# Mixer tail: placement and ordering of the delta-rule value preparation (`bv`, `ce`, `xv`) relative to the spatial-gating block

A Trainium2 kernel in Tile, reviewed for correctness before it was run.

## The reference

~~~python
import jax, jax.numpy as jnp
from jax import lax
import numpy as np
D_MODEL = 1024
BATCH = 1
SEQ = 256
DEPTH = 2
N_AB_LAYERS = (DEPTH + 1) // 2
N_C_LAYERS = DEPTH // 2
DN_HEADS = 4
DN_HEAD_DIM = 128
DN_KEY = DN_HEADS * DN_HEAD_DIM
DN_VAL = DN_HEADS * DN_HEAD_DIM
DN_CONV = 4
DN_CHUNK = 64
SG_GROUPS = 4
SG_GROUP_DIM = 128
SG_WIDTH = SG_GROUPS * SG_GROUP_DIM
SG_CHUNK = 128
POOL_WINDOWS = (2, 4, 8, 16)
POOL_GROUP_DIM = D_MODEL // len(POOL_WINDOWS)
D_FF = 2816
NORM_EPS = 1e-6
MIX_WIDTH = DN_VAL + SG_WIDTH
PROJ_SIZES = (DN_KEY, DN_KEY, DN_VAL, DN_VAL, DN_HEADS, DN_HEADS, SG_WIDTH, SG_WIDTH)
IN_PROJ = int(sum(PROJ_SIZES))
SPLIT_POINTS = tuple(int(s) for s in np.cumsum(PROJ_SIZES)[:-1])
QKV_WIDTH = 2 * DN_KEY + DN_VAL
kernel_name = "hybrid_deltanet_sgmlp_pool_macaron"
def _rmsnorm(x, w):
    xf = x.astype(jnp.float32)
    y = xf * lax.rsqrt(jnp.mean(xf * xf, axis=-1, keepdims=True) + NORM_EPS)
    return (y * w.astype(jnp.float32)).astype(x.dtype)
def _l2norm(x):
    return x * lax.rsqrt(jnp.sum(x * x, axis=-1, keepdims=True) + NORM_EPS)
def _swiglu(h, w_in, w_out):
    gate, up = jnp.split(h @ w_in, 2, axis=-1)
    return (jax.nn.silu(gate) * up) @ w_out
def _causal_dwconv(x, w):
    c = x.shape[-1]
    return lax.conv_general_dilated(
        x, w[:, None, :].astype(x.dtype), window_strides=(1,), padding=[(w.shape[0] - 1, 0)],
        dimension_numbers=("NWC", "WIO", "NWC"), feature_group_count=c)
def _gated_delta_rule(q, k, v, g, beta):
    bsz, t, h, dk = q.shape
    dv = v.shape[-1]
    n, c = t // DN_CHUNK, DN_CHUNK
    def chunk(a):
        return jnp.moveaxis(a.reshape((bsz, n, c, h) + a.shape[3:]), 3, 1)
    q = chunk(_l2norm(q) * dk ** -0.5)
    k = chunk(_l2norm(k))
    v = chunk(v)
    beta = chunk(beta)
    g = jnp.cumsum(chunk(g), axis=-1)
    causal = jnp.tril(jnp.ones((c, c), dtype=bool))
    strict = jnp.tril(jnp.ones((c, c), dtype=bool), k=-1)
    diff = g[..., :, None] - g[..., None, :]
    decay = jnp.where(causal, jnp.exp(jnp.where(causal, diff, 0.0)), 0.0)
    k_beta = k * beta[..., None]
    lower = jnp.where(strict, jnp.einsum('bhncd,bhnsd->bhncs', k_beta, k) * decay, 0.0)
    eye = jnp.eye(c, dtype=q.dtype)
    rhs = jnp.concatenate([v * beta[..., None], k_beta * jnp.exp(g)[..., None]], axis=-1)
    sol = lax.linalg.triangular_solve(eye + lower, rhs, left_side=True, lower=True, unit_diagonal=True)
    u, w = sol[..., :dv], sol[..., dv:]
    attn = jnp.einsum('bhncd,bhnsd->bhncs', q, k) * decay
    q_dec = q * jnp.exp(g)[..., None]
    g_last = g[..., -1]
    k_tail = k * jnp.exp(g_last[..., None] - g)[..., None]
    def step(state, inp):
        q_i, w_i, u_i, a_i, k_i, gl_i = inp
        v_new = u_i - jnp.einsum('bhck,bhkv->bhcv', w_i, state)
        o_i = jnp.einsum('bhck,bhkv->bhcv', q_i, state) + jnp.einsum('bhcs,bhsv->bhcv', a_i, v_new)
        state = state * jnp.exp(gl_i)[..., None, None] + jnp.einsum('bhck,bhcv->bhkv', k_i, v_new)
        return state, o_i
    xs = tuple(jnp.moveaxis(a, 2, 0) for a in (q_dec, w, u, attn, k_tail, g_last))
    state0 = jnp.zeros((bsz, h, dk, dv), q.dtype)
    _, o = lax.scan(step, state0, xs)
    return jnp.transpose(o, (1, 0, 3, 2, 4)).reshape(bsz, t, h, dv)
def _hybrid_ab_mixer(h, w_in, conv_w, a_log, dt_bias, dn_norm, sg_norm, sg_w, sg_b, w_out):
    bsz, t, _ = h.shape
    q, k, v, z, b, a, su, sv = jnp.split(h @ w_in, SPLIT_POINTS, axis=-1)
    qkv = jax.nn.silu(_causal_dwconv(jnp.concatenate([q, k, v], axis=-1), conv_w)).astype(jnp.float32)
    q, k, v = jnp.split(qkv, (DN_KEY, 2 * DN_KEY), axis=-1)
    q = q.reshape(bsz, t, DN_HEADS, DN_HEAD_DIM)
    k = k.reshape(bsz, t, DN_HEADS, DN_HEAD_DIM)
    v = v.reshape(bsz, t, DN_HEADS, DN_HEAD_DIM)
    beta = jax.nn.sigmoid(b.astype(jnp.float32))
    g = -jnp.exp(a_log.astype(jnp.float32)) * jax.nn.softplus(a.astype(jnp.float32) + dt_bias.astype(jnp.float32))
    o = _gated_delta_rule(q, k, v, g, beta)
    zf = z.astype(jnp.float32).reshape(bsz, t, DN_HEADS, DN_HEAD_DIM)
    o = _rmsnorm(o, dn_norm) * jax.nn.silu(zf)
    o_a = o.reshape(bsz, t, DN_VAL).astype(h.dtype)
    su = jax.nn.gelu(su, approximate=False).reshape(bsz, t, SG_GROUPS, SG_GROUP_DIM)
    sv = _rmsnorm(jax.nn.gelu(sv, approximate=False).reshape(bsz, t, SG_GROUPS, SG_GROUP_DIM), sg_norm)
    sv = sv.reshape(bsz, t // SG_CHUNK, SG_CHUNK, SG_GROUPS, SG_GROUP_DIM)
    tri = jnp.tril(jnp.ones((SG_CHUNK, SG_CHUNK), dtype=bool))
    w_s = jnp.where(tri, sg_w, 0.0).astype(sv.dtype)
    mixed = jnp.einsum('gts,bnsgc->bntgc', w_s, sv) + jnp.transpose(sg_b)[:, :, None].astype(sv.dtype)
    o_b = (su * mixed.reshape(bsz, t, SG_GROUPS, SG_GROUP_DIM)).reshape(bsz, t, SG_WIDTH)
    return jnp.concatenate([o_a, o_b], axis=-1) @ w_out
def _pool_mixer(h, pool_w, pool_scale):
    t = h.shape[1]
    hf = h.astype(jnp.float32)
    csum = jnp.cumsum(hf, axis=1)
    pos = jnp.arange(1, t + 1)
    outs = []
    for gi, win in enumerate(POOL_WINDOWS):
        sl = slice(gi * POOL_GROUP_DIM, (gi + 1) * POOL_GROUP_DIM)
        cs = csum[..., sl]
        lag = jnp.pad(cs[:, :-win], ((0, 0), (win, 0), (0, 0)))
        count = jnp.minimum(pos, win).astype(jnp.float32)[None, :, None]
        pooled = ((cs - lag) / count - hf[..., sl]).astype(h.dtype)
        outs.append(pooled @ pool_w[gi])
    return jnp.concatenate(outs, axis=-1) * pool_scale
def setup_inputs(seed: int = 0) -> dict:
    key = jax.random.key(seed)
    ks = jax.random.split(key, 24)
    f32 = jnp.float32
    nrm = lambda k, s, sc: jax.random.normal(k, s, f32) * sc
    gain = lambda k, s: 1.0 + 0.02 * jax.random.normal(k, s, f32)
    x = jax.random.normal(ks[0], (BATCH, SEQ, D_MODEL), f32)
    ffn_norm1 = gain(ks[1], (DEPTH, D_MODEL))
    ffn1_w_in = nrm(ks[2], (DEPTH, D_MODEL, 2 * D_FF), D_MODEL ** -0.5)
    ffn1_w_out = nrm(ks[3], (DEPTH, D_FF, D_MODEL), D_FF ** -0.5)
    mix_norm = gain(ks[4], (DEPTH, D_MODEL))
    ffn_norm2 = gain(ks[5], (DEPTH, D_MODEL))
    ffn2_w_in = nrm(ks[6], (DEPTH, D_MODEL, 2 * D_FF), D_MODEL ** -0.5)
    ffn2_w_out = nrm(ks[7], (DEPTH, D_FF, D_MODEL), D_FF ** -0.5)
    ab_w_in = nrm(ks[8], (N_AB_LAYERS, D_MODEL, IN_PROJ), D_MODEL ** -0.5)
    dn_conv_w = nrm(ks[9], (N_AB_LAYERS, DN_CONV, QKV_WIDTH), DN_CONV ** -0.5)
    dn_a_log = jnp.log(jax.random.uniform(ks[10], (N_AB_LAYERS, DN_HEADS), f32, 1.0, 16.0))
    dt = jnp.exp(jax.random.uniform(ks[11], (N_AB_LAYERS, DN_HEADS), f32, np.log(1e-3), np.log(1e-1)))
    dn_dt_bias = dt + jnp.log(-jnp.expm1(-dt))
    dn_out_norm = gain(ks[12], (N_AB_LAYERS, DN_HEAD_DIM))
    sg_norm = gain(ks[13], (N_AB_LAYERS, SG_GROUPS, SG_GROUP_DIM))
    sg_w = nrm(ks[14], (N_AB_LAYERS, SG_GROUPS, SG_CHUNK, SG_CHUNK), SG_CHUNK ** -0.5)
    sg_b = 1.0 + 0.1 * jax.random.normal(ks[15], (N_AB_LAYERS, SG_GROUPS, SG_CHUNK), f32)
    ab_w_out = nrm(ks[16], (N_AB_LAYERS, MIX_WIDTH, D_MODEL), MIX_WIDTH ** -0.5)
    pool_w = nrm(ks[17], (N_C_LAYERS, len(POOL_WINDOWS), POOL_GROUP_DIM, POOL_GROUP_DIM), POOL_GROUP_DIM ** -0.5)
    pool_scale = gain(ks[18], (N_C_LAYERS, D_MODEL))
    final_norm = gain(ks[19], (D_MODEL,))
    return {"x": x, "ffn_norm1": ffn_norm1, "ffn1_w_in": ffn1_w_in, "ffn1_w_out": ffn1_w_out,
            "mix_norm": mix_norm, "ffn_norm2": ffn_norm2, "ffn2_w_in": ffn2_w_in, "ffn2_w_out": ffn2_w_out,
            "ab_w_in": ab_w_in, "dn_conv_w": dn_conv_w, "dn_a_log": dn_a_log, "dn_dt_bias": dn_dt_bias,
            "dn_out_norm": dn_out_norm, "sg_norm": sg_norm, "sg_w": sg_w, "sg_b": sg_b, "ab_w_out": ab_w_out,
            "pool_w": pool_w, "pool_scale": pool_scale, "final_norm": final_norm}
def reference(x, ffn_norm1, ffn1_w_in, ffn1_w_out, mix_norm, ffn_norm2, ffn2_w_in, ffn2_w_out,
              ab_w_in, dn_conv_w, dn_a_log, dn_dt_bias, dn_out_norm, sg_norm, sg_w, sg_b, ab_w_out,
              pool_w, pool_scale, final_norm):
    for l in range(DEPTH):
        x = x + 0.5 * _swiglu(_rmsnorm(x, ffn_norm1[l]), ffn1_w_in[l], ffn1_w_out[l])
        h = _rmsnorm(x, mix_norm[l])
        i = l // 2
        if l % 2 == 0:
            x = x + _hybrid_ab_mixer(h, ab_w_in[i], dn_conv_w[i], dn_a_log[i], dn_dt_bias[i], dn_out_norm[i],
                                     sg_norm[i], sg_w[i], sg_b[i], ab_w_out[i])
        else:
            x = x + _pool_mixer(h, pool_w[i], pool_scale[i])
        x = x + 0.5 * _swiglu(_rmsnorm(x, ffn_norm2[l]), ffn2_w_in[l], ffn2_w_out[l])
    return _rmsnorm(x, final_norm)
_first_inputs = setup_inputs
def setup_inputs(seed=0):
    import zlib
    import numpy as np
    out = dict(_first_inputs(seed))
    spreads = {}
    factors = {'ffn_norm1': 4.562,
     'mix_norm': 2.858,
     'ffn_norm2': 34.618,
     'dn_out_norm': 98.31,
     'sg_norm': 135.019,
     'pool_scale': 98.797,
     'final_norm': 22.647,
     'sg_b': 17.476}
    for name, (base, spread) in spreads.items():
        noise = np.random.default_rng([zlib.crc32(name.encode()), seed]).standard_normal(out[name].shape)
        drawn = base * np.exp(spread * noise) if base else spread * noise
        out[name] = __import__('jax').numpy.asarray(drawn.astype(out[name].dtype))
    for name, factor in factors.items():
        out[name] = (out[name] * factor).astype(out[name].dtype)
    return out
_drawn_inputs = setup_inputs
def setup_inputs(seed=0):
    import zlib
    import numpy as np
    out = dict(_drawn_inputs(seed))
    spreads = {}
    factors = {'sg_norm': 2.702, 'sg_b': 2.706, 'pool_scale': 5.314, 'final_norm': 2.838}
    for name, (base, spread) in spreads.items():
        noise = np.random.default_rng([zlib.crc32(name.encode()), seed]).standard_normal(out[name].shape)
        drawn = base * np.exp(spread * noise) if base else spread * noise
        out[name] = __import__('jax').numpy.asarray(drawn.astype(out[name].dtype))
    for name, factor in factors.items():
        out[name] = (out[name] * factor).astype(out[name].dtype)
    return out
~~~

## The kernel before

This version deadlocked:

~~~text
DeadlockException: Deadlock detected!
Tile hi_3875 (needed by I-3877, InstTensorCopy from kernel.py::165) is waiting for a slot of tag 'hi' (without tag= or offset=, a tile's tag is its name) of pool 'base' (bufs=4); all of that tag's slots are held by hi_3633, hi_3696, hi_3704, hi_3863.
Tile raw_4082 (needed by I-4083, InstDMACopy from kernel.py::188) is waiting for a slot of tag 'raw' (without tag= or offset=, a tile's tag is its name) of pool 'base' (bufs=3); all of that tag's slots are held by raw_3873, raw_3941, raw_3998.
If the tiles on a line above must be live at the same time, raise bufs= for their tag or give some of them another tag.
  line 855, in kernel: with tile.TileContext(nc) as tc:
~~~

Parts that the change does not touch are left out, as marked.

~~~python
from contextlib import ExitStack
import numpy as np
import concourse.bass as bass
import concourse.tile as tile
from concourse import mybir
from concourse._compat import with_exitstack
F32 = mybir.dt.float32
F32R = mybir.dt.float32r
AF = mybir.ActivationFunctionType
ALU = mybir.AluOpType
PSUM = bass.MemoryType.PSUM
P = 128
D = 1024
KD = D // P
T = 256
DFF = 2816
NF = DFF // P
H = 4
DK = 128
EPS = 1e-6
LINE = 32
HALF = LINE // 2
WIDE = 2048
RAW_BUFS, SPLIT_BUFS = 3, 4
NEG = -1e30
WINS = (2, 4, 8, 16)
LEVELS = (1, 2, 4, 8, 16, 32, 64)
MIX_CHUNKS = (("ba", 260), ("sv", 512), ("k", 512), ("v", 512), ("q", 512), ("z", 260), ("su", 512))
BY_CHANNEL = ("l0a", "l0b", "l1a")
# ... lines 30 to 40 left out
def weight_units():
    units = []
    def ffn(name):
        for f in range(NF):
            units.append((name, "pair", f, "", 2 * KD * P))
        if name in BY_CHANNEL:
            for d in range(KD):
                for h in range(2):
                    units.append((name, "outt", d, h, NF // 2 * P))
                if name == "l1a" and d == 2:
                    units.append(("pool", "w", 0, "", 8 * 256))
        else:
            for u in range(NF // 2):
                units.append((name, "out", u, "", 2 * D))
    ffn("l0a")
    for n, w in MIX_CHUNKS:
        for h in range(2):
            units.append(("mix", "in", n, h, KD // 2 * w))
    for u in range(4):
        units.append(("mix", "out", u, "", 2 * D))
    ffn("l0b")
    ffn("l1a")
    ffn("l1b")
    return units
OUT_ORDER = (4, 5, 6, 7, 0, 1, 2, 3)
def pack_weights(a):
# ... lines 67 to 71 left out
    for name, kind, c, part, n in weight_units():
# ... lines 73 to 91 left out
        assert b.shape == (P, n)
        blocks.append(np.ascontiguousarray(b).reshape(-1))
    return np.concatenate(blocks)
def block_masks():
    i = np.arange(P)
    return np.concatenate([i[:, None] // s == (i[None] // s) ^ 1 for s in LEVELS], 1)
def constants():
    i = np.arange(P)
    s, t = i[:, None], i[None]
    ident = np.eye(P)
    triu = s <= t
    negu = np.where(t >= s, 0.0, NEG)
# ... lines 104 to 106 left out
    for w in WINS:
        inside = (t - s >= 0) & (t - s < w)
        first = inside / np.minimum(t + 1, w) - ident
        later = inside / w - ident
        tail = ((t[:, :16] + P - s >= 0) & (t[:, :16] + P - s < w)) / w
        bands += [first, tail, later]
    f = lambda x: np.ascontiguousarray(x, np.float32)
    return f(ident), f(np.concatenate([mix, block_masks()], 1)), f(np.concatenate(bands, 1))
MIXC = (3 + len(LEVELS)) * P
G_COL = {"l0a": 0, "mix": 8, "l0b": 16, "l1a": 24, "pool": 32, "l1b": 40}
CONV_COL, DNN_COL, SGB_COL, ALOG_COL, DT_COL, PSC_COL, NPRM = 48, 96, 97, 101, 109, 117, 125
def pack_params(a):
    cols = np.empty((P, NPRM), np.float32)
    for name, (src, l) in {"l0a": ("ffn_norm1", 0), "mix": ("mix_norm", 0), "l0b": ("ffn_norm2", 0),
                           "l1a": ("ffn_norm1", 1), "pool": ("mix_norm", 1), "l1b": ("ffn_norm2", 1)}.items():
        cols[:, G_COL[name]:G_COL[name] + KD] = a[src][l].reshape(KD, P).T
    cols[:, CONV_COL:CONV_COL + 48] = a["dn_conv_w"][0].reshape(4, 12, P).transpose(2, 1, 0).reshape(P, 48)
# ... lines 124 to 131 left out
def trunk(ctx: ExitStack, tc: tile.TileContext, x_in, xt_in, wts, prm_in, ident_in, mixc_in, band_in,
          sgw_in, sgn_in, pscale_in, fin_in, out):
    nc = tc.nc
    pe, dve, act, pool = nc.tensor, nc.vector, nc.scalar, nc.gpsimd
    base = ctx.enter_context(tc.tile_pool(name="base", bufs=1))
    def row(tag):
        return base.tile([P, LINE], F32, tag=tag, name=tag, bufs=2)
    def gap(of, name="gap", n=HALF):
        of.tile([P, n], F32, name=name)
    mhalf = base.tile([P, LINE], F32, name="mhalf")
# ... lines 142 to 144 left out
    ps = ctx.enter_context(tc.tile_pool(name="ps", bufs=1, space=PSUM))
    prm = base.tile([P, P], F32, name="prm")
    nc.scalar.dma_start(out=prm[:, :NPRM], in_=prm_in)
    act.preload_act_table_set("silu_and_others")
    def bank():
        return ps.tile([P, 512], F32, tag="mm", name="mm", bufs=4)
    def chain(t):
        return ps.tile([P, 512], F32, tag=f"acc{t}", name=f"acc{t}", bufs=2)
    xth = base.tile([P, KD, 2, P], F32R, name="xth")
    xtl = base.tile([P, KD, 2, P], F32R, name="xtl")
    xt = base.tile([P, KD, 2, P], F32, name="xt")
    ident = base.tile([P, P], F32, name="ident")
    ones = base.tile([P, P], F32, name="ones")
    pool.memset(ones, 1.0)
    pool.memset(mhalf, -0.5)
    junk = base.tile([P, 512], mybir.dt.bfloat16, name="junk")
    def power(out, in_):
        pool.tensor_tensor(out=out, in0=in_, in1=mhalf[:, :in_.shape[1]], op=ALU.pow)
    def split(hi, lo, src, gain=None):
        if gain is None:
# ... lines 165 to 173 left out
    def load_next():
        u = len(loaded)
        n = units[u][-1]
        raw = base.tile([P, WIDE], F32, tag="raw", name="raw", bufs=RAW_BUFS)
        loaded.append(raw)
        src = wts[int(offsets[u]):int(offsets[u]) + P * n].rearrange("(p n) -> p n", p=P)
        if u == 0:
# ... lines 181 to 190 left out
    def split_next(pieces=2):
# ... lines 192 to 196 left out
        streamed = kind == "out" and name != "mix" or c in ("ba", "sv", "z", "su")
        if name == "pool":
            hi, lo = special["pool"]
        else:
            parts = [base.tile([P, WIDE + LINE], F32R, tag=n, name=n, bufs=SPLIT_BUFS) for n in ("hi", "lo")]
            hi, lo = (a[:, HALF * streamed:HALF * streamed + WIDE] for a in parts)
        if u == 0:
            gap(base, "gap2")
            pieces = 4
        divided.append((hi, lo))
        if n == 4 * 260:
            raw, hi, lo = (a.rearrange("p (k c) -> p k c", k=4) for a in (raw, hi, lo))
# ... lines 209 to 232 left out
    def transposed(src, t, b):
        return [pe.transpose(out=b[:, i * P:(i + 1) * P], in_=src[:, i * P:(i + 1) * P], identity=ident) for i in range(4)][0]
    def products(b, pairs, start, stop):
        n = len(pairs)
# ... lines 237 to 258 left out
    class Norm:
# ... lines 260 to 262 left out
        def add(self, k):
            sq = base.tile([P, T], F32, tag="sq", name="sq", bufs=2)
# ... lines 265 to 271 left out
        def means(self):
            b = chain(0)
            parts = (self.sum, self.last) if self.apart else (self.sum,)
            for t in range(2):
# ... lines 276 to 284 left out
        def spread(self):
            rd = base.tile([P, 2, P], F32, tag="rd", name="rd", bufs=1)
            dve.tensor_tensor(out=rd, in0=ident.unsqueeze(1).broadcast_to([P, 2, P]),
                              in1=self.r2.unsqueeze(2).broadcast_to([P, 2, P]), op=ALU.mult)
            b = chain(1)
            pe.matmul(out=b[:, :T], lhsT=ones, rhs=rd.rearrange("p t c -> p (t c)"), start=True, stop=True)
            self.rb = base.tile([P, T], F32, tag="rb", name="rb", bufs=2)
# ... lines 292 to 298 left out
    def ffn(name, norm, after, fill=None):
        with tc.tile_pool(name="ffn_" + name, bufs=1) as fp:
# ... lines 301 to 304 left out
            hh = fp.tile([P, NF, 2, P], F32R, name="hh")
            hl = fp.tile([P, NF, 2, P], F32R, name="hl")
# ... lines 307 to 311 left out
            for f in range(NF):
# ... lines 313 to 332 left out
                if fill and f in fill:
                    fill[f]()
                waiting.append((f, gate, up))
                if f < 2:
                    continue
                todo, waiting = waiting, []
                for g, gate, up in todo:
                    sg = fp.tile([P, T], F32, tag="sg", name="sg", bufs=2)
                    dve.tensor_tensor(out=sg, in0=gate, in1=norm.rb, op=ALU.mult)
                    act.activation(out=sg, in_=sg, func=AF.Silu)
                    hid = fp.tile([P, T], F32, tag="hid", name="hid", bufs=2)
                    dve.tensor_tensor(out=hid, in0=up, in1=sg, op=ALU.mult)
                    split(all_tokens(hh, g), all_tokens(hl, g), hid)
            if name in BY_CHANNEL:
                for d in range(KD):
                    acc = chain(d % 2)[:, :T]
                    for h in range(2):
                        ahead = 1 if name == "l1a" and d == KD - 1 and h else 2
# ... lines 351 to 354 left out
                    y = fp.tile([P, T], F32, tag="y", name="y", bufs=2)
# ... lines 356 to 359 left out
            else:
                rh = fp.tile([P, LINE], F32, name="rh")
# ... lines 362 to 364 left out
    def out_by_token(name, tile_of, nu, scales, after, held=2):
        acc = [[chain(t) for _ in range(2)] for t in range(2)]
        def some(k, w, t, n, first, last):
            ah, al = tile_of(k, t)
# ... lines 369 to 395 left out
    def constants_in():
        for n, ap, shape in (("mixc", mixc_in, [P, MIXC]), ("sgn", sgn_in.partition_broadcast(P), [P, 512]),
                             ("sgw", sgw_in, [P, H, P])):
            consts[n] = consts["pool"].tile(shape, F32, name=n)
            nc.sync.dma_start(out=consts[n], in_=ap)
        pool.tensor_tensor(out=consts["sgw"], in0=consts["sgw"], in1=consts["mixc"][:, :P].unsqueeze(1).broadcast_to([P, H, P]),
                           op=ALU.mult)
    norm = Norm()
# ... lines 404 to 412 left out
    special["first"] = first
    special[3] = lambda: nc.sync.dma_start(out=ident, in_=ident_in)
    special[6] = constants_in
    with tc.tile_pool(name="start", bufs=1) as sp:
        warm = sp.tile([P, 256], F32, name="warm")
        pool.memset(warm, 0.0)
        b = bank()
        for _ in range(6):
# ... lines 421 to 426 left out
    with tc.tile_pool(name="consts", bufs=1) as consts["pool"]:
# ... lines 428 to 430 left out
    with tc.tile_pool(name="pl", bufs=1) as pp:
        band = pp.tile([P, 4, 2 * P + 16], F32, name="band")
        nc.sync.dma_start(out=band, in_=band_in.rearrange("p (g c) -> p g c", g=4))
        xw = pp.tile([P, 2, D], F32, name="xw")
        special["pool"] = [pp.tile([P, WIDE], F32R, name=n) for n in ("ph", "pl")]
        sums = []
        def group(g, ks):
            if g == 0 and not sums:
                special["w"] = blocks_of(take("pool", "w"), 256, 0, KD)
                sums.extend([[bank() for _ in range(2)] for _ in range(2)])
            c = slice(g % 2 * 256, g % 2 * 256 + 256)
# ... lines 442 to 447 left out
        band_r = pp.tile([P, 4, 2 * P + 16], F32, name="band_r")
        ends = (0, P + 16, 2 * P + 16)
        def pool_input(d):
            if d < KD - 1:
                channel_done(norms[4], d, G_COL["pool"])
                if d == 2:
                    group(0, (0, 1))
# ... lines 455 to 457 left out
            for g in range(4):
                for t in range(2):
# ... lines 460 to 462 left out
                    else:
                        act.activation(out=band_r[:, g, c], in_=band[:, g, c], func=AF.Copy, scale=norms[4].r[t])
            x_split(d, G_COL["pool"])
            group(1, (2, 3))
            group(2, (4, 5))
# ... lines 468 to 486 left out
    x_pool = ctx.enter_context(tc.tile_pool(name="x", bufs=1))
    x = x_pool.tile([P, 2, D], F32, name="x")
    def by_token(t, half):
        def f():
            b = chain(t)
            for i in range(4):
                pe.transpose(out=b[:, i * P:(i + 1) * P], in_=xt[:, 4 * half + i, t, :], identity=ident)
            act.copy(out=x[:, t, half * 512:(half + 1) * 512], in_=b)
        return f
    fin_pool = ctx.enter_context(tc.tile_pool(name="fin", bufs=1))
    fin = fin_pool.tile([P, D], F32, name="fin")
    nc.sync.dma_start(out=fin, in_=fin_in.partition_broadcast(P))
    sums = [fin_pool.tile([P, LINE], F32, name=f"ss{t}") for t in range(2)]
    outs = [fin_pool.tile([P, D], F32, name=f"o{t}") for t in range(2)]
    def final(t, j, c, last):
# ... lines 502 to 508 left out
        r = fin_pool.tile([P, LINE], F32, tag="rp", name="rp", bufs=2)[:, 0:1]
# ... lines 510 to 516 left out
def mixer(tc, e):
    nc = tc.nc
    pe, dve, act, pool = nc.tensor, nc.vector, nc.scalar, nc.gpsimd
    bank, take, project, products_t, power = e["bank"], e["take"], e["project"], e["products_t"], e["power"]
    prm, ident, junk, ones, x_all = e["prm"], e["ident"], e["junk"], e["ones"], e["x_all"]
    chain, consts, blocks_of = e["chain"], e["consts"], e["blocks_of"]
    split, transposed, xt = e["split"], e["transposed"], e["xt"]
    norm, after = e["norms"][1], e["to_channel"](e["norms"][2], "l0b")
# ... lines 525 to 527 left out
    with tc.tile_pool(name="mx", bufs=1) as mp:
        def small(n, name):
            return mp.tile([P, n], F32, tag=name, name=name)
        def heads(name, bufs=1):
            return mp.tile([P, H, P], F32, tag=name, name=name, bufs=bufs)
        def wide(name="wide", dtype=F32):
            return mp.tile([P, H, T + 8], dtype, tag="wide", name=name, bufs=2)
        def flat(a):
            return a.rearrange("p h t -> p (h t)")[:, :1024]
        def per_head(s, n=P):
            return s.unsqueeze(2).broadcast_to([P, s.shape[1], n])
        wides = [wide(), wide()]
        sv = mp.tile([P, 2, 512], F32, tag="sv", name="sv")
        sgl = mp.tile([P, 4, 2, P], F32R, name="sgl")
        mixc, sgn, ws = consts["mixc"], consts["sgn"], consts["sgw"]
        triu, negu, negl = (mixc[:, i * P:(i + 1) * P] for i in range(3))
        masks = [mixc[:, i * P:(i + 1) * P].unsqueeze(1).broadcast_to([P, 2, P]) for i in range(3, 3 + len(LEVELS))]
        zs = mp.tile([P, 2, 512], F32, name="zs")
        ba = mp.tile([P, 2, 8], F32, name="ba")
        banks = project(260, load(260), True)
        norm.means()
        norm.spread()
        r, rb = norm.r, norm.rb
        for t in range(2):
            dve.tensor_scalar(out=ba[:, t, :], in0=banks[t][:, :8], scalar1=r[t], scalar2=None, op0=ALU.mult)
            act.activation(out=zs[:, t, :252], in_=banks[t][:, 8:260], func=AF.Silu, scale=r[t])
        def th(s):
            return s.rearrange("p (t h) -> p t h", t=2)
        beta, zz, ea, nab = small(8, "beta"), small(8, "zz"), small(8, "ea"), small(8, "nab")
        act.activation(out=th(beta), in_=ba[:, :, 0:4], func=AF.Exp, scale=-1.0)
        act.activation(out=ea, in_=prm[:, ALOG_COL:ALOG_COL + 8], func=AF.Exp)
        dve.tensor_tensor(out=th(zz), in0=ba[:, :, 4:8], in1=th(prm[:, DT_COL:DT_COL + 8]), op=ALU.add)
        dve.scalar_tensor_tensor(out=nab, in0=zz, scalar=-1.0, in1=zz, op0=ALU.mult, op1=ALU.min)
        en, s1, s2, q1 = small(8, "en"), small(8, "s1"), small(8, "s2"), small(8, "q1")
        act.activation(out=en, in_=nab, func=AF.Exp)
        dve.tensor_scalar(out=beta, in0=beta, scalar1=1.0, scalar2=None, op0=ALU.add)
        dve.reciprocal(out=beta, in_=beta)
        dve.tensor_scalar(out=s1, in0=en, scalar1=2.0, scalar2=None, op0=ALU.add)
        dve.reciprocal(out=s1, in_=s1)
        dve.tensor_tensor(out=s1, in0=s1, in1=en, op=ALU.mult)
        dve.tensor_tensor(out=s2, in0=s1, in1=s1, op=ALU.mult)
        dve.tensor_scalar(out=q1, in0=s2, scalar1=1.0 / 17, scalar2=None, op0=ALU.mult)
        for n in (15, 13, 11, 9, 7, 5, 3):
            dve.scalar_tensor_tensor(out=q1, in0=q1, scalar=1.0 / n, in1=s2, op0=ALU.add, op1=ALU.mult)
        dve.scalar_tensor_tensor(out=q1, in0=q1, scalar=1.0, in1=s1, op0=ALU.add, op1=ALU.mult)
        dve.tensor_scalar(out=q1, in0=q1, scalar1=2.0, scalar2=None, op0=ALU.mult)
        dve.scalar_tensor_tensor(out=q1, in0=zz, scalar=0.0, in1=q1, op0=ALU.max, op1=ALU.add)
        graw = small(8, "graw")
        dve.scalar_tensor_tensor(out=graw, in0=q1, scalar=-1.0, in1=ea, op0=ALU.mult, op1=ALU.mult)
        gcs, egc = small(8, "gcs"), small(8, "egc")
        b = chain(0)
        pe.matmul(out=b[:, :8], lhsT=triu, rhs=graw, start=True, stop=True)
        dve.tensor_copy(out=gcs, in_=b[:, :8])
        act.activation(out=egc, in_=gcs, func=AF.Exp)
        dt, dl = [], []
        for t in range(2):
            gb = chain(t)
            gr = heads("yv", 2)
            act.copy(out=gr, in_=per_head(graw[:, 4 * t:4 * t + 4]))
            for h in range(H):
                pe.matmul(out=gb[:, h * P:(h + 1) * P], lhsT=gr[:, h, :], rhs=triu, start=True, stop=True)
            a, c = heads(f"dt{t}"), heads(f"dl{t}")
            for h in range(H):
                gh, gc = gb[:, h * P:(h + 1) * P], gcs[:, 4 * t + h:4 * t + h + 1]
                dve.scalar_tensor_tensor(out=c[:, h, :], in0=gh, scalar=gc, in1=negl, op0=ALU.subtract, op1=ALU.min,
                                         reverse0=True)
                dve.scalar_tensor_tensor(out=a[:, h, :], in0=gh, scalar=gc, in1=negu, op0=ALU.subtract, op1=ALU.min)
            act.activation(out=c, in_=c, func=AF.Exp)
            act.activation(out=a, in_=a, func=AF.Exp)
            dt.append(a)
            dl.append(c)
        banks = project(512, load(512), False)
        for t in range(2):
            act.activation(out=sv[:, t, :], in_=banks[t], func=AF.Identity, scale=r[t])
        def conv(first):
            y = mp.tile([P, H, T], F32, name=f"y{first}")
            pre = (wides.pop() if wides else wide())[:, :, :T + 3]
            pool.memset(pre[:, :, 0:3], 0.0)
            halves = load(512)
            for j in range(2):
                b = bank()
                for i in range(2):
                    o = b[:, i * T:(i + 1) * T]
                    c = slice((2 * j + i) * P, (2 * j + i + 1) * P)
                    for k in range(KD):
                        wh, wl = halves[k // 4][k % 4]
                        products_t(o, (wh[:, c], wl[:, c]), x_all(k), k == 0, k == KD - 1)
                dve.tensor_tensor(out=pre[:, 2 * j:2 * j + 2, 3:], in0=b.rearrange("p (i t) -> p i t", i=2),
                                  in1=rb.unsqueeze(1).broadcast_to([P, 2, T]), op=ALU.mult)
            for i in range(H):
                w = CONV_COL + 4 * (first + i)
                act.activation(out=y[:, i, :], in_=pre[:, i, 0:T], func=AF.Identity, scale=prm[:, w:w + 1])
                for j in range(1, 4):
                    dve.scalar_tensor_tensor(out=y[:, i, :], in0=pre[:, i, j:j + T], scalar=prm[:, w + j:w + j + 1],
                                             in1=y[:, i, :], op0=ALU.mult, op1=ALU.add)
            act.activation(out=y, in_=y, func=AF.Silu)
            return y
        nrm = mp.tile([P, 16], F32, name="nrm")
        def norms(y, at):
            sq = (wides.pop() if wides else wide())[:, :, :T]
            act.activation(out=sq, in_=y, func=AF.Square)
            b = chain(1)
            for t in range(2):
                for h in range(H):
                    c = 4 * t + h
                    pe.matmul(out=b[:, c:c + 1], lhsT=sq[:, h, t * P:(t + 1) * P], rhs=ones[:, 0:1], start=True, stop=True)
            dve.tensor_scalar(out=nrm[:, at:at + 8], in0=b[:, :8], scalar1=EPS, scalar2=None, op0=ALU.add)
        kt = conv(4)
        norms(kt, 0)
        cc, rk = small(8, "cc"), small(8, "rk")
        dve.reciprocal(out=cc, in_=nrm[:, 0:8])
        dve.tensor_tensor(out=cc, in0=cc, in1=beta, op=ALU.mult)
        power(rk, nrm[:, 0:8])
        def two_heads(b):
            return b[:, :2 * P].rearrange("p (i c) -> p i c", i=2)
        def diagonal(d, s, n=2):
            v = d[:, :4 * P + 2 * s].rearrange("p (u r) -> p u r", u=2)[:, :, :2 * P]
            v = v[:, :, n * P:(n + 1) * P] if n < 2 else v
            return v.rearrange("p u (b c) -> p b u c", c=2 * s)[:, :, :, :s]
        def blocks(a, s):
            return a.rearrange("p i (b u c) -> p (i b) u c", u=2, c=s)
        nt, low, up = [], [], []
        for t in range(2):
            c = dl[t]
            b = chain(t)
            for h in range(H):
                kk = kt[:, h, t * P:(t + 1) * P]
                pe.matmul(out=b[:, h * P:(h + 1) * P], lhsT=kk, rhs=kk, start=True, stop=True)
            for h in range(H):
                dve.scalar_tensor_tensor(out=c[:, h, :], in0=b[:, h * P:(h + 1) * P], scalar=cc[:, 4 * t + h:4 * t + h + 1],
                                         in1=c[:, h, :], op0=ALU.mult, op1=ALU.mult)
            b = chain(t)
            for h in range(H):
                pe.transpose(out=b[:, h * P:(h + 1) * P], in_=c[:, h, :], identity=ident)
            n = mp.tile([P, 2, P], F32, name=f"nt{t}")
            dve.tensor_tensor(out=n, in0=two_heads(b), in1=c[:, 2:, :], op=ALU.add)
            nt.append(n)
            tmp = mp.tile([P, 2, P], F32, tag="tmp", name="tmp", bufs=2)
            dve.tensor_tensor(out=tmp, in0=two_heads(b[:, 2 * P:]), in1=c[:, :2, :], op=ALU.add)
            for lst, src in ((low, tmp), (up, n)):
                d = mp.tile([P, 5 * P], F32, name=f"inv{t}{len(low) - len(up)}")
                act.copy(out=d[:, :4 * P].rearrange("p (h c) -> p h c", h=H), in_=ident.unsqueeze(1).broadcast_to([P, H, P]))
                m = mp.tile([P, 2, P], F32, tag="tmp", name="tmp", bufs=2)
                dve.tensor_tensor(out=m, in0=src, in1=masks[0], op=ALU.mult)
                dve.tensor_tensor(out=diagonal(d, 1), in0=diagonal(d, 1), in1=blocks(m, 1), op=ALU.subtract)
                lst.append(d)
        for mask, s in list(zip(masks, LEVELS))[1:]:
            for t in range(2):
                c = mp.tile([P, 2, P], F32, tag=f"off{t}", name="off")
                pool.tensor_tensor(out=c, in0=nt[t], in1=mask, op=ALU.mult)
                y = mp.tile([P, 2, P], F32, tag="yf", name="yf", bufs=2)
                b = chain(t)
                for i in range(2):
                    pe.matmul(out=b[:, i * P:(i + 1) * P], lhsT=c[:, i, :], rhs=diagonal(low[t], s, i), start=True, stop=True)
                act.copy(out=y, in_=two_heads(b))
                d = mp.tile([P, 2, P], F32, tag="df", name="df", bufs=2)
                act.copy(out=blocks(d, s), in_=diagonal(up[t], s))
                b, bt = chain(t), chain(t)
                for i in range(2):
                    pe.matmul(out=b[:, i * P:(i + 1) * P], lhsT=d[:, i, :], rhs=y[:, i, :], start=True, stop=True)
                for i in range(2):
                    pe.matmul(out=bt[:, i * P:(i + 1) * P], lhsT=y[:, i, :], rhs=d[:, i, :], start=True, stop=True)
                for d, q in ((low[t], b), (up[t], bt)):
                    dve.tensor_tensor(out=diagonal(d, s), in0=diagonal(d, s), in1=blocks(two_heads(q), s), op=ALU.subtract)
        def inverse_t(t, h):
            i = 2 * P + (h % 2) * P
            return (up if h < 2 else low)[t][:, i:i + P]
        vt = conv(8)
        qt = conv(0)
        norms(qt, 8)
        at = []
        for t in range(2):
            b = chain(t)
            for h in range(H):
                pe.matmul(out=b[:, h * P:(h + 1) * P], lhsT=kt[:, h, t * P:(t + 1) * P], rhs=qt[:, h, t * P:(t + 1) * P],
                          start=True, stop=True)
            a = heads(f"dl{t}")
            dve.tensor_tensor(out=a, in0=b.rearrange("p (h c) -> p h c", h=H), in1=dt[t], op=ALU.mult)
            at.append(a)
        rq = small(8, "rq")
        power(rq, nrm[:, 8:16])
        dve.tensor_scalar(out=rq, in0=rq, scalar1=DK ** -0.5, scalar2=None, op0=ALU.mult)
        b = chain(0)
        for h in range(H):
            pe.transpose(out=b[:, h * P:(h + 1) * P], in_=kt[:, h, 0:P], identity=ident)
        ktail = heads("ktail")
        dve.tensor_tensor(out=ktail, in0=b.rearrange("p (h c) -> p h c", h=H),
                          in1=dt[0][:, :, P - 1:P].broadcast_to([P, H, P]), op=ALU.mult)
        banks = project(260, load(260), False)
        for t in range(2):
            act.activation(out=zs[:, t, 252:], in_=banks[t][:, :260], func=AF.Silu, scale=r[t])
        raw_sv, sv = sv, flat(wide()).rearrange("p (t c) -> p t c", t=2)
        act.activation(out=sv, in_=raw_sv, func=AF.Gelu)
        for t in range(2):
            ms, f = small(4, f"sms{t}"), small(4, f"sf{t}")
            for h in range(H):
                c = slice(h * P, (h + 1) * P)
                act.activation(out=junk[:, :P], in_=sv[:, t, c], func=AF.Square, accum_out=ms[:, h:h + 1])
            dve.tensor_scalar(out=ms, in0=ms, scalar1=1.0 / P, scalar2=EPS, op0=ALU.mult, op1=ALU.add)
            power(f, ms)
            for h in range(H):
                c = slice(h * P, (h + 1) * P)
                dve.scalar_tensor_tensor(out=sv[:, t, c], in0=sv[:, t, c], scalar=f[:, h:h + 1], in1=sgn[:, c],
                                         op0=ALU.mult, op1=ALU.mult)
        su = flat(wide()).rearrange("p (t c) -> p t c", t=2)
        banks = project(512, load(512), False)
        for t in range(2):
            act.activation(out=su[:, t, :], in_=banks[t], func=AF.Gelu, scale=r[t])
        mixed = []
        for j in range(2):
            b = chain(t)
            for i in range(2):
                h = 2 * j + i
                pe.matmul(out=b[:, i * T:(i + 1) * T], lhsT=ws[:, h, :], rhs=sv[:, :, h * P:(h + 1) * P], start=True, stop=True)
            mixed.append(b)
        for t in range(2):
            for h in range(H):
                c = slice(h * P, (h + 1) * P)
                m = mixed[h // 2][:, (h % 2) * T + t * P:(h % 2) * T + (t + 1) * P]
                dve.scalar_tensor_tensor(out=su[:, t, c], in0=m, scalar=prm[:, SGB_COL + h:SGB_COL + h + 1],
                                         in1=su[:, t, c], op0=ALU.add, op1=ALU.mult)
        def out_tiles(parts, src, t, gain=None, here=False):
            b = chain(t)
            first = transposed(src, t, b)
            if here:
                tc.keep_in_program_order(first)
            split(parts[0][:, :, t, :], parts[1][:, :, t, :], b.rearrange("p (k t) -> p k t", k=4), gain)
        sg_parts = (mp.tile([P, 4, 2, P], F32R, tag="sv", name="sgh"), sgl)
        for t in range(2):
            out_tiles(sg_parts, su[:, t, :], t)
        bv, ce = small(8, "bv"), small(8, "ce")
        pool.tensor_tensor(out=bv, in0=beta, in1=rk, op=ALU.mult)
        dve.scalar_tensor_tensor(out=ce, in0=cc, scalar=-1.0, in1=egc, op0=ALU.mult, op1=ALU.mult)
        state = heads("state")
        for t in range(2):
            b = chain(t)
            for h in range(H):
                pe.transpose(out=b[:, h * P:(h + 1) * P], in_=vt[:, h, t * P:(t + 1) * P], identity=ident)
            xv = heads("xv", 2)
            o = heads("o", 2)
            dve.tensor_tensor(out=xv, in0=b.rearrange("p (h c) -> p h c", h=H), in1=per_head(bv[:, 4 * t:4 * t + 4]),
                              op=ALU.mult)
            if t == 1:
                b, bq = chain(t), chain(t)
                for h in range(H):
                    pe.matmul(out=b[:, h * P:(h + 1) * P], lhsT=kt[:, h, P:], rhs=state[:, h, :], start=True, stop=True)
                for h in range(H):
                    dve.scalar_tensor_tensor(out=xv[:, h, :], in0=b[:, h * P:(h + 1) * P], scalar=ce[:, 4 + h:5 + h],
                                             in1=xv[:, h, :], op0=ALU.mult, op1=ALU.add)
                for h in range(H):
                    pe.matmul(out=bq[:, h * P:(h + 1) * P], lhsT=qt[:, h, P:], rhs=state[:, h, :], start=True, stop=True)
                dve.tensor_tensor(out=o, in0=bq.rearrange("p (h c) -> p h c", h=H), in1=per_head(egc[:, 4:8]), op=ALU.mult)
            b = chain(t)
            for h in range(H):
                pe.matmul(out=b[:, h * P:(h + 1) * P], lhsT=inverse_t(t, h), rhs=xv[:, h, :], start=True, stop=True)
            yv = heads("yv", 2)
            act.copy(out=yv, in_=b.rearrange("p (h c) -> p h c", h=H))
            if t == 0:
                b = chain(t)
                for h in range(H):
                    pe.matmul(out=b[:, h * P:(h + 1) * P], lhsT=ktail[:, h, :], rhs=yv[:, h, :], start=True, stop=True)
                act.copy(out=state, in_=b.rearrange("p (h c) -> p h c", h=H))
            b = chain(t)
            for h in range(H):
                pe.matmul(out=b[:, h * P:(h + 1) * P], lhsT=at[t][:, h, :], rhs=yv[:, h, :], start=True, stop=True)
            if t == 0:
                act.copy(out=o, in_=b.rearrange("p (h c) -> p h c", h=H))
            else:
                dve.tensor_tensor(out=o, in0=b.rearrange("p (h c) -> p h c", h=H), in1=o, op=ALU.add)
            ms, f = small(4, f"ms{t}"), small(4, f"f{t}")
            rqt = rq[:, 4 * t:4 * t + 4]
            for h in range(H):
                act.activation(out=junk[:, :P], in_=o[:, h, :], func=AF.Square, scale=rqt[:, h:h + 1], accum_out=ms[:, h:h + 1])
            dve.tensor_scalar(out=ms, in0=ms, scalar1=1.0 / DK, scalar2=EPS, op0=ALU.mult, op1=ALU.add)
            power(f, ms)
            dve.tensor_tensor(out=f, in0=f, in1=rqt, op=ALU.mult)
            for h in range(H):
                dve.scalar_tensor_tensor(out=o[:, h, :], in0=o[:, h, :], scalar=f[:, h:h + 1],
                                         in1=zs[:, t, h * P:(h + 1) * P], op0=ALU.mult, op1=ALU.mult)
            e.setdefault("oa", []).append(o)
        banks = [bank() for _ in range(4)]
        def some(k, i, w, d):
            c = slice(i * D + d * P, i * D + (d + 1) * P)
            parts = sg_parts if k >= 4 else dn_parts
            acts = [a[:, k % 4].rearrange("p t c -> p (t c)") for a in parts]
            products_t(banks[d // 2][:, (d % 2) * T:(d % 2 + 1) * T], [a[:, c] for a in w], acts,
                       k == OUT_ORDER[0] and d % 2 == 0, k == OUT_ORDER[-1] and d % 2 == 1, skip_group_check=True)
        dn_parts = tuple(flat(wide(n, F32R)).rearrange("p (k t c) -> p k t c", k=4, t=2) for n in ("dnh", "dnl"))
        ready = {12: 0, 25: 1}
        for u in range(2):
            w = take("mix", "out", 1, 1)
            for i in range(2):
                for d in range(KD):
                    t = ready.get((2 * u + i) * KD + d)
                    if t is not None:
                        out_tiles(dn_parts, e["oa"][t].rearrange("p h c -> p (h c)"), t, prm[:, DNN_COL:DNN_COL + 1], True)
                    some(OUT_ORDER[2 * u + i], i, w, d)
        held = [take("mix", "out", 1, 1) for _ in range(2)]
        for d in range(KD):
            for u in range(2):
                for i in range(2):
                    some(OUT_ORDER[4 + 2 * u + i], i, held[u], d)
            xs = xt[:, d].rearrange("p t c -> p (t c)")
            dve.tensor_tensor(out=xs, in0=banks[d // 2][:, (d % 2) * T:(d % 2 + 1) * T], in1=xs, op=ALU.add)
            after(d)
def kernel(**inputs):
    import concourse.bacc as _bacc
    from concourse.bass_utils import run_bass_kernel_spmd as _run
    a = {k: np.asarray(v) for k, v in inputs.items()}
    ident, mixc, band = constants()
    x = np.ascontiguousarray(a["x"][0])
    arrays = {
        "x": x,
        "xt": np.ascontiguousarray(x.T.reshape(KD, P, 2, P).transpose(1, 0, 2, 3)),
        "wts": pack_weights(a),
        "prm": pack_params(a),
        "ident": ident,
        "mixc": mixc,
        "band": band,
        "sgw": np.ascontiguousarray(a["sg_w"][0].transpose(2, 0, 1)),
        "sgn": np.ascontiguousarray(a["sg_norm"][0].reshape(-1)),
        "pscale": np.ascontiguousarray(a["pool_scale"][0]),
        "fin": np.ascontiguousarray(a["final_norm"]),
    }
    nc = _bacc.Bacc("TRN2", target_bir_lowering=False, num_devices=1)
    args = [nc.dram_tensor(f"in_{n}", v.shape, F32, kind="ExternalInput").ap() for n, v in arrays.items()]
    out = nc.dram_tensor("out_y", (T, D), F32, kind="ExternalOutput").ap()
    with tile.TileContext(nc) as tc:
        trunk(tc, *args, out)
    r = _run(nc, [{f"in_{n}": v for n, v in arrays.items()}], core_ids=[0])
    return r.results[0]["out_y"].reshape(1, T, D)
~~~

## The change

The change prepares the delta-rule right-hand sides earlier. For both token tiles, the transposes of `vt` and the scaling by `bv` now stand before the spatial-gating matmuls, and the two results wait in `xvs`. Each VectorE multiply is pinned with `tc.keep_in_program_order`. This shortens the serial chain that the output projection waits for, and it is meant to clear the slot deadlock on `hi`.

~~~diff
--- before.py
+++ after.py
@@ -732,8 +732,20 @@
         su = flat(wide()).rearrange("p (t c) -> p t c", t=2)
         banks = project(512, load(512), False)
         for t in range(2):
             act.activation(out=su[:, t, :], in_=banks[t], func=AF.Gelu, scale=r[t])
+        bv, ce = small(8, "bv"), small(8, "ce")
+        pool.tensor_tensor(out=bv, in0=beta, in1=rk, op=ALU.mult)
+        dve.scalar_tensor_tensor(out=ce, in0=cc, scalar=-1.0, in1=egc, op0=ALU.mult, op1=ALU.mult)
+        xvs = []
+        for t in range(2):
+            b = chain(t)
+            for h in range(H):
+                pe.transpose(out=b[:, h * P:(h + 1) * P], in_=vt[:, h, t * P:(t + 1) * P], identity=ident)
+            xv = heads("xv", 2)
+            tc.keep_in_program_order(dve.tensor_tensor(
+                out=xv, in0=b.rearrange("p (h c) -> p h c", h=H), in1=per_head(bv[:, 4 * t:4 * t + 4]), op=ALU.mult))
+            xvs.append(xv)
         mixed = []
         for j in range(2):
             b = chain(t)
             for i in range(2):
@@ -754,20 +766,12 @@
             split(parts[0][:, :, t, :], parts[1][:, :, t, :], b.rearrange("p (k t) -> p k t", k=4), gain)
         sg_parts = (mp.tile([P, 4, 2, P], F32R, tag="sv", name="sgh"), sgl)
         for t in range(2):
             out_tiles(sg_parts, su[:, t, :], t)
-        bv, ce = small(8, "bv"), small(8, "ce")
-        pool.tensor_tensor(out=bv, in0=beta, in1=rk, op=ALU.mult)
-        dve.scalar_tensor_tensor(out=ce, in0=cc, scalar=-1.0, in1=egc, op0=ALU.mult, op1=ALU.mult)
         state = heads("state")
         for t in range(2):
-            b = chain(t)
-            for h in range(H):
-                pe.transpose(out=b[:, h * P:(h + 1) * P], in_=vt[:, h, t * P:(t + 1) * P], identity=ident)
-            xv = heads("xv", 2)
+            xv = xvs[t]
             o = heads("o", 2)
-            dve.tensor_tensor(out=xv, in0=b.rearrange("p (h c) -> p h c", h=H), in1=per_head(bv[:, 4 * t:4 * t + 4]),
-                              op=ALU.mult)
             if t == 1:
                 b, bq = chain(t), chain(t)
                 for h in range(H):
                     pe.matmul(out=b[:, h * P:(h + 1) * P], lhsT=kt[:, h, P:], rhs=state[:, h, :], start=True, stop=True)
~~~

## The check

The check is the build for the chip, then a run in the instruction-level simulator with its race detector on. The run must end, and the outputs must be finite and agree with the reference within bounds. The ways it can end:

A. it passes
B. a data race: two accesses to the same memory (SBUF, PSUM or DRAM) that nothing orders, a PSUM bank conflict among them
C. a semaphore race: a wait that different increments can meet, or an increment or clear that is not ordered with a wait and can change what the wait sees
D. deadlock or hang: instructions wait on each other for ever, whether the build finds the cycle, the simulator stops, or the run times out
E. NaN or inf turns up in an output or on the way
F. wrong values: finite, but they differ from the reference by more than the check allows
G. a read of memory that was never written or still holds another tile's data, or an access out of bounds
H. the build refuses the kernel: no space, an operand or instruction that the hardware rules do not allow, or a check of the builder such as low-precision accumulation
I. the chip stops the program with an error

## The review, before the run

**Reading the old deadlock.** The tile numbers fit the output loop. From `hi_3633` to `hi_3696` is 63 ids: 48 matmuls, 7 for `out_tiles` and 8 for one load and split. From `hi_3696` to `hi_3704` is 8 ids, which fits the two `held` takes. The held slots are then probably out1, out2, out3 and the first `l0b` pair, with the second `l0b` pair waiting.

The split copy is a tensor copy in `split`. `out_tiles` also calls that branch on PSUM data. No PSUM tile is listed as waiting. The likely picture is that an `l0b` split had no free slot. Out2 and out3 could not be released until `o` of t=1 was finished.

**Least trusted place: the VectorE order between `xv` and the end of `o[1]`.** The release of out2 and out3 still hangs on the pinned transposes at `ready = {12: 0, 25: 1}`. The tail of t=1 (`o` add, `ms`, `f`, four `scalar_tensor_tensor`) is not pinned, so an `l0b` split could still get ahead of it.

Two things improve:
- In tag `acc0`, `vt` used to come after the gating transposes. Its four transposes and the `xv` multiply therefore sat on the critical chain. They now precede `sg`, which saves roughly 2 µs.
- If the pin holds back all later VectorE work, splits written after it cannot start before `xv[1]`. Three output units of VectorE time, plus several µs of chain work, come before an `l0b` split can be chosen. The chain to the last `o[1]` operation is about 15 to 18 µs. The second `l0b` split, which stalled before, then likely lands after it. The margin is not large, and it depends on the cost model.

**New cycles through the pin.** `xv[1]` needs `vt` transposes, `bv` and, through the pin, the VectorE operation written before it.
- `mixed` uses `chain(t)` with the leftover t=1, as before, so it takes both `acc1` slots. The second must wait for a free slot, which `xv[1]` can give by releasing `vt`'s bank.
- TensorE could stall there only if an earlier VectorE operation still needed TensorE. The last doubling level, both `at` products and the `ktail` transposes are all written earlier in their tags and are ready sooner. No cycle found.
- The `su` splits before the pin need the slots of `q`, which TensorE frees without later VectorE work.

**Buffers.** `heads("xv", 2)` has two slots and exactly two tiles, now both live together; two suffice. `o` still has two. `small(8, "bv")` and `small(8, "ce")` are the same tiles, moved. No SBUF or PSUM is added: `mm` 4, `acc0` 2 and `acc1` 2 make the 8 banks that the Trainium skill's "PSUM — Partial Sum Buffer" gives.

**Data.** `beta`, `rk`, `cc` and `egc` are written well before the new place. `vt` is final after `conv(8)`. The t=1 update still reads and writes `xv` in place through `xv = xvs[t]`. The formulas are unchanged, so numerics match.

**Operands.** The multiply reads one PSUM input and one SBUF broadcast, as before. GpSimd touches only SBUF in `bv`.

**Races.** Reads and writes go through tracked tiles, and the pin adds order only. Each transpose region is written before its single reader.

**Downstream.** The `l0b2` split needs out2, which needs the t=1 `dn_parts` split. That split becomes ready before out1 is released, so it wins by priority. `l0b4` needs the last `x` add, with two whole splits between.

The remaining doubt is a second slot deadlock of the same kind, since nothing orders the `l0b` splits after `o[1]` explicitly.

Chances: A 0.55, B 0.02, C 0.01, D 0.36, E 0.01, F 0.02, G 0.01, H 0.02, I 0.00.

Forecast: A

## The result

The version deadlocked.

~~~text
DeadlockException: Deadlock detected!
Tile hi_3875 (needed by I-3877, InstTensorCopy from kernel.py::165) is waiting for a slot of tag 'hi' (without tag= or offset=, a tile's tag is its name) of pool 'base' (bufs=4); all of that tag's slots are held by hi_3633, hi_3696, hi_3704, hi_3863.
Tile raw_4082 (needed by I-4083, InstDMACopy from kernel.py::188) is waiting for a slot of tag 'raw' (without tag= or offset=, a tile's tag is its name) of pool 'base' (bufs=3); all of that tag's slots are held by raw_3873, raw_3941, raw_3998.
If the tiles on a line above must be live at the same time, raise bufs= for their tag or give some of them another tag.
  line 859, in kernel: with tile.TileContext(nc) as tc:
~~~

## The repair

A later version passed the same check. Against the failing version:

~~~diff
--- before.py
+++ after.py
@@ -224,20 +224,23 @@
             load_next()
             if len(loaded) <= u + 1 + ahead:
                 split_next(pieces)
         while len(divided) < min(u + 1 + ahead, len(loaded)):
             split_next(pieces)
         return divided[u]
     def blocks_of(parts, w, k0, n):
         hi, lo = parts
         return [(hi[:, i * w:(i + 1) * w], lo[:, i * w:(i + 1) * w]) for i in range(k0, k0 + n)]
-    def transposed(src, t, b):
-        return [pe.transpose(out=b[:, i * P:(i + 1) * P], in_=src[:, i * P:(i + 1) * P], identity=ident) for i in range(4)][0]
+    def transposed(src, t, b, here=False):
+        for i in range(4):
+            p = pe.transpose(out=b[:, i * P:(i + 1) * P], in_=src[:, i * P:(i + 1) * P], identity=ident)
+            if here:
+                tc.keep_in_program_order(p)
     def products(b, pairs, start, stop):
         n = len(pairs)
         for i, ((ah, _), (wh, wl)) in enumerate(pairs):
             pe.matmul(out=b, lhsT=ah, rhs=wh, start=start and i == 0, stop=False)
             pe.matmul(out=b, lhsT=ah, rhs=wl, start=False, stop=False)
         for i, ((_, al), (wh, _)) in enumerate(pairs):
             pe.matmul(out=b, lhsT=al, rhs=wh, start=False, stop=stop and i == n - 1)
     def products_t(b, w, act_parts, start, stop, **more):
         (wh, wl), (ah, al) = w, act_parts
@@ -754,21 +757,19 @@
             mixed.append(b)
         for t in range(2):
             for h in range(H):
                 c = slice(h * P, (h + 1) * P)
                 m = mixed[h // 2][:, (h % 2) * T + t * P:(h % 2) * T + (t + 1) * P]
                 dve.scalar_tensor_tensor(out=su[:, t, c], in0=m, scalar=prm[:, SGB_COL + h:SGB_COL + h + 1],
                                          in1=su[:, t, c], op0=ALU.add, op1=ALU.mult)
         def out_tiles(parts, src, t, gain=None, here=False):
             b = chain(t)
-            first = transposed(src, t, b)
-            if here:
-                tc.keep_in_program_order(first)
+            transposed(src, t, b, here)
             split(parts[0][:, :, t, :], parts[1][:, :, t, :], b.rearrange("p (k t) -> p k t", k=4), gain)
         sg_parts = (mp.tile([P, 4, 2, P], F32R, tag="sv", name="sgh"), sgl)
         for t in range(2):
             out_tiles(sg_parts, su[:, t, :], t)
         state = heads("state")
         for t in range(2):
             xv = xvs[t]
             o = heads("o", 2)
             if t == 1:
~~~

## Why

**What the ids show.** The waiter is `hi_3875`. The oldest held raw tile is `raw_3873`, and the other two held ones come after `hi_3875` in code. So `hi_3875` is the split of `raw_3873`, loaded just before it.

- From `hi_3696` to `hi_3704` is 8 ids with no room for matmuls, so they come from the two takes in `held = [take("mix", "out", 1, 1) for _ in range(2)]`.
- From `hi_3633` to `hi_3696` is 63 ids. That fits 48 matmuls, 7 for `out_tiles` and 8 for one load and split, so `hi_3633` comes from the `u == 1` take.
- If one of the two 1s is the `ahead` of `take`, whose signature is left out, each take splits the next unit. The holders are then out2, out3 and the `l0b` pairs 0 and 1, and the waiter is pair 2.

**Code order.** The holders out2 and out3 are made first. Their last readers are the matmuls of the `held` loop, written before the `l0b` trips. The waiter is written after those readers, so in program order its slot would be free. The likely way for it to block is that work that the `held` loop needs was held back. Line 165 appears to open the no-gain branch of `split`. The gating `out_tiles` uses that branch on PSUM.

**The gap that allows it.** `transposed` ends in `for i in range(4)][0]`, and `out_tiles` does `tc.keep_in_program_order(first)`. Only the transpose of head 0 is passed to `tc.keep_in_program_order`, and only after all four are written. Of `o` it reads `o[:, 0, :]` alone; heads 1 to 3 are written by three further `scalar_tensor_tensor` calls.

At count 25 in `ready`, 7 calls of `some` remain, which is 21 matmuls. They use `OUT_ORDER[3]`, which is 7, and so read only `sg_parts`. They can run ahead of the t=1 transposes. That can free out1 while the t=1 half of `dn_parts` does not yet exist, but it does not by itself hold back the work that out2 and out3 need.

On the reading above, pair 1 then takes out1's slot and the copy for pair 2 comes next. All four slots are full. The copy waits for out2 or out3. They wait for the `held` matmuls, which wait for the t=1 split and perhaps for the scaling of heads 1 to 3. At least part of that work is held back. `raw_4082` is a consequence, because `raw_3873` cannot be released before its split runs.

**The reviewed change.** Moving `bv`, `ce` and `xv` and pinning the `xv` multiply acts before this point. Tag, ids and slots in the message are the same as before it. The moved lines lie ahead of `hi_3633` in both versions, so equal ids alone prove little, but the outcome did not change either.

**The repair.** The loop in `transposed` with `tc.keep_in_program_order(p)`, and the call `transposed(src, t, b, here)`, hold all four transposes. Each transpose is then pinned right after it is written, and the t=1 split can be ready. No check is switched off, no slot is added, and no other line differs. No line orders the `l0b` copies after the t=1 split.

**Not settled.** The exact meaning of the pin and the scheduler's times are not shown. Nor is it known whether the call for t=0, for t=1 or both mattered. If `ahead` is 0, the holders are out1, out2, out3 and pair 0, and the stall falls before the t=1 pin is passed. Whether the repair passes without the hoisted `xv` was not run.

## On a chip

The build stops, so no program reaches a chip.

## The review in hindsight

The review found the right region and gave D 0.36, but closed it with this step: "That split becomes ready before out1 is released, so it wins by priority." It seems to have assumed that all four t=1 transposes stood before out1's last matmuls. The printed code pins one per call: `transposed` returns `[...][0]`, and `out_tiles` pins `first`. Reading where the call stands would have shown that `first` is pinned only after all four transposes are written.

The review also rested on estimated times ("roughly 2 µs", "15 to 18 µs") although the scheduler's times are not printed and no line fixes that order. It read the waiter in the old message as the second `l0b` pair; on the reading above the waiter is pair 2, which it took up under Downstream as `l0b2` and dismissed with the step quoted. It did say correctly that nothing orders the `l0b` splits after `o[1]` explicitly. The old deadlock, unexplained in detail, should have weighed more than the shorter chain.

## What to carry to other kernels

When an ordering call is meant to hold a group of instructions, check which instructions it really receives, and when; here one of four was pinned, after all four were written. When a change is meant to clear a slot deadlock, list the holders, find each holder's last reader, and ask which line holds back the work that reader needs. A shorter dependency chain elsewhere does not remove such a line: this build failed with the same two tile lines in its message after the chain was moved.
